# A change to a kernel

A Trainium2 kernel in Tile. Each change is traced through the code before it is run; then its result is given, and at the end why.

## The inputs

From the reference program:

~~~python
D_MODEL = 2048
BATCH = 1
SEQ = 256
DEPTH = 2
GRID_W = 64
CTX_LEN = 256
N_MIXERS = 3
EXPAND = 2
D_BRANCH = EXPAND * D_MODEL
FNET_GROUPS = 16
FNET_GROUP_DIM = D_BRANCH // FNET_GROUPS
ATTN_HEAD_DIM = 64
ATTN_Q_HEADS = D_BRANCH // ATTN_HEAD_DIM
ATTN_KV_HEADS = 8
ATTN_GROUP = ATTN_Q_HEADS // ATTN_KV_HEADS
WINDOW = 128
ATTN_BLOCK = 128
ROPE_BASE = 10000.0
GMLP_CHUNK = 128
GMLP_GROUPS = 16
GMLP_GROUP_DIM = D_BRANCH // GMLP_GROUPS
EPS = 1e-6
NEG_INF = -1e30
kernel_name = 'hybrid_fnet_swa_gmlp_prefix_dit'
_drawn_inputs = setup_inputs
def setup_inputs(seed: int = 0) -> dict:
    key = jax.random.key(seed)
    ks = jax.random.split(key, 18)
    n_of = [len(range(m, DEPTH, N_MIXERS)) for m in range(N_MIXERS)]
    kvw2 = 2 * ATTN_KV_HEADS * ATTN_HEAD_DIM
    def nrm(k, shape, s):
        return jax.random.normal(k, shape, jnp.float32) * s
    return {
        'x': nrm(ks[0], (BATCH, SEQ, D_MODEL), 1.0),
        'c': nrm(ks[1], (BATCH, D_MODEL), 1.0),
        'ctx': nrm(ks[2], (BATCH, CTX_LEN, D_MODEL), 1.0),
        'c_ctx': nrm(ks[3], (D_MODEL,), 1.0),
        'norm_g': 1.0 + nrm(ks[4], (DEPTH, D_MODEL), 0.02),
        'ada_w': nrm(ks[5], (DEPTH, D_MODEL, 3 * D_MODEL), 0.5 * D_MODEL ** -0.5),
        'ada_b': nrm(ks[6], (DEPTH, 3 * D_MODEL), 0.02),
        'w_out': nrm(ks[7], (DEPTH, D_BRANCH, D_MODEL), D_BRANCH ** -0.5),
        'fnet_w_in': nrm(ks[8], (n_of[0], D_MODEL, 2 * D_BRANCH), D_MODEL ** -0.5),
        'fnet_w_mix': nrm(ks[9], (n_of[0], FNET_GROUPS, FNET_GROUP_DIM, FNET_GROUP_DIM), FNET_GROUP_DIM ** -0.5),
        'attn_w_in': nrm(ks[10], (n_of[1], D_MODEL, 2 * D_BRANCH + kvw2), D_MODEL ** -0.5),
        'attn_sink': nrm(ks[11], (n_of[1], ATTN_Q_HEADS), 0.5),
        'gmlp_w_in': nrm(ks[12], (n_of[2], D_MODEL, 3 * D_BRANCH), D_MODEL ** -0.5),
        'gmlp_w_s': nrm(ks[13], (n_of[2], GMLP_GROUPS, GMLP_CHUNK, GMLP_CHUNK), GMLP_CHUNK ** -0.5),
        'gmlp_b_s': 1.0 + nrm(ks[14], (n_of[2], GMLP_GROUPS, GMLP_CHUNK), 0.02),
        'gmlp_ln_g': 1.0 + nrm(ks[15], (n_of[2], D_BRANCH), 0.02),
        'gmlp_ln_b': nrm(ks[16], (n_of[2], D_BRANCH), 0.02),
        'final_g': 1.0 + nrm(ks[17], (D_MODEL,), 0.02),
    }
def setup_inputs(seed=0):
    import zlib
    import numpy as np
    out = dict(_drawn_inputs(seed))
    spreads = {}
    factors = {'ctx': 4.084, 'norm_g': 8.0, 'ada_b': 4.499, 'attn_sink': 8.0, 'final_g': 2.823}
    for name, (base, spread) in spreads.items():
        noise = np.random.default_rng([zlib.crc32(name.encode()), seed]).standard_normal(out[name].shape)
        drawn = base * np.exp(spread * noise) if base else spread * noise
        out[name] = __import__('jax').numpy.asarray(drawn.astype(out[name].dtype))
    for name, factor in factors.items():
        out[name] = (out[name] * factor).astype(out[name].dtype)
    return out
~~~

## The kernel

This version passes the check below. Parts that the changes do not touch are left out, as marked.

~~~python
from contextlib import ExitStack, contextmanager, nullcontext
import numpy as np
import concourse.bass as bass
import concourse.tile as tile
from concourse import mybir
from concourse._compat import with_exitstack
from concourse.masks import make_identity
F32 = mybir.dt.float32
F32R = mybir.dt.float32r
F16 = mybir.dt.float16
AF = mybir.ActivationFunctionType
ALU = mybir.AluOpType
AX = mybir.AxisListType
P = 128
D = 2048
KT = D // P
DB = 4096
NB = DB // P
N = 256
# ... lines 20 to 26 left out
def tile_dit(ctx: ExitStack, tc: tile.TileContext, a: dict, out: bass.AP):
    nc = tc.nc
    V, S, PE, GP = nc.vector, nc.scalar, nc.tensor, nc.gpsimd
    const = ctx.enter_context(tc.tile_pool(name="const", bufs=1))
    rawp = ctx.enter_context(tc.tile_pool(name="raw", bufs=3))
    wsp = ctx.enter_context(tc.tile_pool(name="ws", bufs=6))
# ... lines 33 to 38 stand in the diff
        t = rawp.tile([P, D], F32, tag="raw", name="raw")
        n = src.shape[-1]
        last_dma[0] = (q or nc.sync).dma_start(t[:, :n], src).ins
        return t
    last_dma = [None]
    def act(dt=F32):
        return actp.tile([P, 512], dt, tag="act", name="act")
# ... lines 46 to 49 left out
    last_cast, last_sub = [None], [None]
    def split(h, l, src, eng=V):
        last_cast[0] = S.copy(h, src).ins
        last_sub[0] = eng.tensor_tensor(l, src, h.bitcast(F32), op=ALU.subtract).ins
    def half_split(t, i):
        h = wsp.tile([P, 1024], F32R, tag="ws", name="wh")
        l = wsp.tile([P, 1024], F32R, tag="ws", name="wl")
        split(h, l, t[:, i * 1024 : (i + 1) * 1024])
# ... lines 58 to 60 left out
    def squares(t, c):
        for i in range(2):
            junk = actp.tile([P, 1024], BF16, tag="act", name="sq")
# ... lines 64 to 84 left out
        V.tensor_scalar(s.bitcast(I32), s.bitcast(I32), 23, None, op0=ALU.logical_shift_left)
# ... lines 86 to 89 left out
        V.tensor_scalar(x, s.bitcast(I32), n, None, op0=ALU.logical_shift_right)
        return x
    def weight_scale(b, ea):
        x, up, dn = tiny(I32), tiny(), tiny()
        V.tensor_scalar(x, all_sum(b).bitcast(I32), 24, 23, op0=ALU.logical_shift_right, op1=ALU.logical_shift_left)
        V.tensor_scalar(up.bitcast(I32), x, -1.0, 204.0 * 2**23, op0=ALU.mult, op1=ALU.add)
        V.tensor_scalar(dn.bitcast(I32), x, ea, 2.0**23, op0=ALU.add, op1=ALU.max)
        return up, dn
    def col_sum(cols):
        t = tiny()
        V.tensor_reduce(t, cols, axis=AX.X, op=ALU.add)
        return as_b(t)
    def sum_scale(b):
        s, x, up = tiny(), tiny(I32), tiny()
        V.tensor_scalar(s, all_sum(b), 2.0**-70, None, op0=ALU.max)
        V.tensor_scalar(x, s.bitcast(I32), 24, 23, op0=ALU.logical_shift_right, op1=ALU.logical_shift_left)
        V.tensor_scalar(up.bitcast(I32), x, -1.0, 204.0 * 2**23, op0=ALU.mult, op1=ALU.add)
        return x, up
    def split16(t, i, up):
        w = wsp.tile([P, 2, 1024], F16, tag="ws", name="wf")
        src = t[:, i * 1024 : (i + 1) * 1024]
        last_cast[0] = S.activation(w[:, 0], src, AF.Copy, scale=up).ins
        last_sub[0] = V.scalar_tensor_tensor(w[:, 1], src, up, w[:, 0], op0=ALU.mult, op1=ALU.subtract).ins
        return w[:, 0], w[:, 1]
    def ws_split(t):
        return [half_split(t, i) for i in range(2)]
    def mm3(o, wh, wl, xh, xl, start, stop):
        PE.matmul(o, wh, xh, start=start, stop=False)
        PE.matmul(o, wh, xl, start=False, stop=False)
        return PE.matmul(o, wl, xh, start=False, stop=stop).ins
    def rsqrt(pool, src, w, tag, ahead=None, high=None):
# ... lines 121 to 129 left out
        V.tensor_tensor(t, r, r, op=ALU.mult)
# ... lines 131 to 133 left out
        V.scalar_tensor_tensor(r, t, 1.5, r, op0=ALU.add, op1=ALU.mult)
# ... lines 135 to 160 left out
        m = wsp.tile([P, 8, 127], F32, tag="ws", name="wm")
        fold_end[0] = V.tensor_tensor(m, v[:, :, 0, :], v[:, :, 1, :], op=ALU.subtract).ins
        if g < 2:
            t = wsp.tile([P, 8, 127], F32, tag="ws", name="wp")
# ... lines 165 to 173 left out
        l = wfp.tile([P, 8, 127], F32R, tag="wf", name=f"w{nm}l")
        h = wfp.tile([P, 8, 127], F32R, tag="wf", name=f"w{nm}h")
# ... lines 176 to 192 left out
    sx = sta.enter_context(tc.tile_pool(name="sx", reuse_waits="tile", bufs=1))
    with tc.tile_pool(name="st", reuse_waits="tile", bufs=1, side="right") as st:
# ... lines 195 to 202 left out
        sxd = std.enter_context(tc.tile_pool(name="sxd", reuse_waits="tile", bufs=1, side="right"))
# ... lines 204 to 214 left out
        def raw_st(src, until, slots=7, kind=None):
            slot = min([r for r in ring[:slots] if kind in (None, r[0])], key=lambda r: r[1])
# ... lines 217 to 267 left out
                hl = [wsp.tile([P, 1024], F32R, tag="ws", name=n_) for n_ in ("xh", "xl")]
# ... lines 269 to 307 left out
        def u_step(g, nm, k):
# ... lines 309 to 317 left out
            wh, wl = wu[g][k // 8][nm]
# ... lines 319 to 340 left out
        units = {2: (4, 5, 6), 3: (7, 8), 4: (9, 10, 11), 5: (12, 13), 6: (14, 15)}
# ... lines 342 to 391 left out
        wfp = us.enter_context(tc.tile_pool(name="wfp", reuse_waits="tile", bufs=8))
# ... lines 393 to 403 left out
        ua = us.enter_context(tc.tile_pool(name="ua", reuse_waits="tile", bufs=2))
# ... lines 405 to 408 left out
            mt = wsp.tile([P, 2, GD], F32, tag="ws", name="mt")
# ... lines 410 to 435 left out
        wsr = wsp.tile([P, 512], F32, tag="ws", name="wsr")
# ... lines 437 to 449 left out
        spw = wsp.tile([P, 1024], F32R, tag="ws", name="spw")
# ... lines 451 to 484 left out
            l = wsp.tile([P, 8, 127], F32R, tag="ws", name=f"w{nm}l")
            h = wsp.tile([P, 8, 127], F32R, tag="ws", name=f"w{nm}h")
# ... lines 487 to 493 left out
            m = wsp.tile([P, 8, 127], F32, tag="ws", name="wm")
# ... lines 495 to 538 left out
    up = us.enter_context(tc.tile_pool(name="up", reuse_waits="tile", bufs=2))
# ... lines 540 to 553 left out
    def h_scale(b):
        x = exponent(all_sum(b), 23)
        V.tensor_scalar(ea, x, -91.0, 2.0**23, op0=ALU.add, op1=ALU.mult)
        up = up_by(x, 268.0)
        for t in (gs0, sh0):
            V.tensor_scalar(t, t, up, None, op0=ALU.mult)
    for g in range(G):
# ... lines 561 to 617 left out
        def part(xs, ks=range(KT)):
# ... lines 619 to 621 left out
            for k in ks:
                for nm, c0, c1 in xs:
                    wh, wl = w[k // 8][nm]
# ... lines 625 to 652 left out
        def mix(g=g, mh=mh, ml=ml, ph=ph, pl=pl, pqh=pqh, pql=pql, sp=sp):
            for db in range(2):
# ... lines 655 to 665 left out
                ft = up.tile([P, 2, N], F32, tag="ft", name="ft")
# ... lines 667 to 682 left out
    def ada_jobs():
        for pieces in ((0,), (1, 2, 3)):
            for kh in range(2):
# ... lines 686 to 690 left out
                order = [(i, fg) for i in pieces for fg in range(8)]
                if kh == 1 and len(pieces) == 3:
                    thirds = [(3, fg) for fg in range(8)]
                    order = order[:4] + [o for pair in zip(order[4:12], thirds) for o in pair] + order[12:16]
                if True:
                    for i, fg in order:
                        for f in range(2):
                            q = slice(f * 1024, f * 1024 + 1024)
                            if f == 0:
                                wf = adat.tile([P, 1024], F32, tag="zr", name="zr", bufs=2)
                                nc.sync.dma_start(wf, a["adw"][i, kh, fg][:, q])
                            else:
                                wf = wsp.tile([P, 1024], F32, tag="ws", name="wa")
# ... lines 704 to 713 left out
    adat = lay0.enter_context(tc.tile_pool(name="adat", bufs=1))
# ... lines 715 to 720 left out
    ek, upk, dnk, kw = (keepc[:, c : c + 1] for c in range(4))
# ... lines 722 to 751 left out
    def half_scale(sw, sums_):
        x, up = sum_scale(sums_[0])
# ... lines 754 to 762 left out
    with tc.tile_pool(name="yp", reuse_waits="tile", bufs=32) as ypool:
        ys = []
# ... lines 765 to 783 left out
        def y_split0(i):
            for j in range(2):
                k = i % 16 * 2 + j
                if k < 28:
                    if i < 16:
                        t = (ypool if k > 1 else actp).tile([P, 1024], F16, tag="y" if k > 1 else "act", name="y")
                        h, l, up = t[:, 0:512], t[:, 512:1024], ysc[:, 1:2]
# ... lines 791 to 793 left out
                else:
                    h, l, up = act(F32R), act(F32R), osc[i // 16][1]
# ... lines 796 to 798 left out
        if True:
# ... lines 800 to 810 left out
            zt, sc, sb = {}, {}, {4 + i: as_b(nrm[:, 38 + 2 * i : 40 + 2 * i]) for i in range(2)}
# ... lines 812 to 817 left out
            for kg in range(4):
# ... lines 819 to 828 left out
                for j in range(4):
                    k = kg * 4 + j
                    wh, wl = w[j // 2]
# ... lines 832 to 840 left out
            for b in range(4, NB):
# ... lines 842 to 851 left out
                for k in range(KT):
# ... lines 853 to 865 left out
                    wh, wl = w[k // 8]
# ... lines 867 to 906 left out
        def h1_scale():
# ... lines 908 to 912 left out
            up = up_by(x, 268.0)
# ... lines 914 to 920 left out
        for i in range(32):
# ... lines 922 to 952 left out
            with tc.issue_after(last_sub[0]):
                for _ in range(ada_rate.get(i, 1)):
                    next(ada)
            edge = kg in (0, 15)
            for j, b in [(j, b) for b in range(8) for j in range(2)] if edge else [(j, b) for j in range(2) for b in range(8)]:
                q = slice(b * P, (b + 1) * P)
# ... lines 959 to 964 left out
                with tc.issue_after(st_end[0]) if last else nullcontext():
                    e = mm3(o[b], w[j][0][:, q], w[j][1][:, q], *yy[i, j], kg + j == 0, kg * 2 + j == NB - 1)
# ... lines 967 to 970 left out
    x1d = dram.tile([2, P, D], F32, name="x1d")
    gated = dram.tile([1, D], F32, name="gated")
# ... lines 973 to 989 left out
    V.tensor_tensor(r4l, r4, r4h.bitcast(F32), op=ALU.subtract)
# ... lines 991 to 998 left out
        for c, tb in ((0, 0), (0, 1), (1, 0), (1, 1), (2, 0)):
            x1_turn(tb, c)
    r_ps = [psum()[:, 0:N] for _ in range(2)]
# ... lines 1002 to 1007 left out
    l1c = ctx.enter_context(tc.tile_pool(name="l1c", reuse_waits="tile", bufs=1))
# ... lines 1009 to 1014 left out
    def roped(dst, src, tb, pool, tag="rt", eng=V, tab=rope):
        t2 = pool.tile([P, 512], F32, tag=tag, name="rt")
        sv = src.rearrange("p (h d) -> p h d", d=64)
        eng.tensor_tensor(dst.rearrange("p (h d) -> p h d", d=64), sv, tab[:, 0, tb, :].unsqueeze(1).broadcast_to([P, 8, 64]), op=ALU.mult)
        s4 = src.rearrange("p (h a t i) -> p h a t i", a=2, t=2, i=16)
        t4 = t2.rearrange("p (h a t i) -> p h a t i", a=2, t=2, i=16)
        sn = tab[:, 1, tb, :].rearrange("p (a t i) -> p a t i", a=2, t=2)
# ... lines 1022 to 1028 stand in the diff
        ksc = h1p.tile([P, 7], F32, name="ksc", bufs=1)
        kx, ku, hdn = (ksc[:, c : c + 1] for c in (4, 5, 6))
        sqs1 = h1p.tile([P, 8, 2], F32, name="sqs1", bufs=1)
        ident16 = h1p.tile([P, P], F16, name="ident16", bufs=1)
        S.copy(ident16, ident)
        kT = []
        with tc.tile_pool(name="kvp", reuse_waits="tile", bufs=2) as kvp:
            ends = []
            oner = kvp.tile([P, P], F32R, name="oner", bufs=1)
            S.activation(oner, ident, AF.Identity, bias=1.0, scale=0.0)
            for k in range(KT):
                if k % 2 == 0:
                    zx.append(h1p.tile([P, 1024], F16, tag="h1", name="hzx"))
                z2 = zx[k // 2][:, k % 2 * 512 : k % 2 * 512 + 512], kvp.tile([P, 512], F16, tag="hz", name="hz", bufs=16)
                t = kvp.tile([P, 512], F32, tag="ht", name="ht")
                for s in range(2):
                    q = slice(s * N, (s + 1) * N)
                    h, l = (z2[s][:, c : c + N] for c in (0, N))
                    V.scalar_tensor_tensor(t[:, q], x1[k][:, q], gsz[:, k, s : s + 1], r_bc1[:, q] if k else r_ps[s], op0=ALU.mult, op1=ALU.mult)
                    with tc.issue_after(a_end) if (k, s) == (0, 1) else nullcontext():
                        a_ = S.activation(h, t[:, q], AF.Identity, bias=shz[:, k, s : s + 1]).ins
                    with tc.issue_after(e) if (k, s) == (0, 1) else nullcontext():
                        e = V.scalar_tensor_tensor(l, t[:, q], shz[:, k, s : s + 1], h, op0=ALU.add, op1=ALU.subtract).ins
# ... lines 1052 to 1059 left out
                hz.append(z2)
            scn = kvp.tile([P, 27], F32, name="scn", bufs=1)
            def sums2(act_only):
                for n in range(len(pend)):
                    t, c = pend.pop(0)
# ... lines 1065 to 1068 left out
            def loads2(n):
                for j in [next(scans1) for _ in range(n)]:
# ... lines 1071 to 1073 left out
            o = [[psum() for _ in range(2)] for _ in range(4)]
            for kg in range(8):
                with tc.issue_after(ends[max(kg * 2 - 1, 0)][0] if kg else sq_end[0]), tc.issue_after(ends[max(kg * 2 - 1, 0)][1]):
                    if kg:
                        wr = raw(a["wkv"][kg])
                    w = []
                    for i in range(2):
                        w.append(split16(wr, i, upk) if kg or i else w0)
                        with tc.issue_after(last_cast[0]), tc.issue_after(ends[min(kg * 4 + i * 2 + 1, 15)][0]):
# ... lines 1083 to 1086 left out
                if kg == 7:
                    with tc.issue_after(last_sub[0]):
                        V.tensor_scalar(rope, rope, dnk, None, op0=ALU.mult)
                        V.tensor_scalar(hdn, dnk, 0.5, None, op0=ALU.mult)
                for j in range(2):
                    k = kg * 2 + j
                    wh, wl = w[j]
                    for tb in range(4):
                        zt, c = hz[k][tb // 2], tb % 2 * P
                        for kv in range(2):
                            q = slice(kv * 512, (kv + 1) * 512)
                            mm3(o[tb][kv], zt[:, c : c + P], zt[:, N + c : N + c + P], wh[:, q], wl[:, q], k == 0, k == KT - 1)
# ... lines 1099 to 1141 left out
        def layer1_f32(sl):
# ... lines 1143 to 1155 left out
                n = rawp.tile([P, D], F32, tag="raw", name="raw")
# ... lines 1157 to 1162 left out
            def head(h, r, q, kT, v, oo):
                pT = wsp.tile([P, 4, N], F32, tag="ws", name="pT")
                for tb in range(2):
# ... lines 1166 to 1170 left out
                    S.activation(p, o, AF.Exp, bias=m[:, 0:1], scale=-1.0, accum_out=m[:, 1:2])
# ... lines 1172 to 1179 left out
                for kb in range(4):
                    PE.matmul(oo, v[:, kb], pT[:, kb], start=kb == 0, stop=kb == 3)
            for hk in range(8):
                oq = [psum() for _ in range(2)]
                for kg in range(4):
                    w = raw(a["wq"][hk, kg])
                    for k in range(kg * 4, kg * 4 + 4):
                        for tb in range(2):
                            PE.matmul(oq[tb], hT[:, k, tb * P : (tb + 1) * P], w[:, k % 4 * 512 : k % 4 * 512 + 512], start=k == 0, stop=k == KT - 1)
                qT = wsp.tile([P, 4, N], F32, tag="ws", name="qT")
                for tb in range(2):
                    qr = act()
                    roped(qr, oq[tb], tb, actp, "act", tab=tab)
                    o = psum()
                    for j in range(4):
                        PE.transpose(o[:, j * P : (j + 1) * P], qr[:, j * P : (j + 1) * P], ident)
                    S.copy(qT[:, :, tb * P : (tb + 1) * P], o.rearrange("p (j c) -> p j c", j=4))
                two = actp.tile([P, 4, 2, 64], F32, tag="act", name="two")
                for i in range(2):
                    V.tensor_copy(two[:, :, i], kv[0][:, :, hk * 64 : hk * 64 + 64])
# ... lines 1200 to 1204 left out
                for j in range(4):
                    b = hk * 4 + j
                    oo, oz = psum()[:, 0:N], psum()[:, 0:N]
                    for hh in range(2):
                        r = slice(hh * 64, hh * 64 + 64)
                        head(2 * b + hh, r, qT[:, j], kT, kv[1][:, :, hk * 64 : hk * 64 + 64], oo[r])
                    w = raw(a["wz1"][b])
                    for k in range(KT):
                        PE.matmul(oz, w[:, k * P : (k + 1) * P], hT[:, k], start=k == 0, stop=k == KT - 1)
                    t = act()[:, 0:N]
                    S.activation(t, oz, AF.Tanh, scale=0.5)
                    V.scalar_tensor_tensor(t, t, 1.0, oz, op0=ALU.add, op1=ALU.mult)
                    V.scalar_tensor_tensor(yT[:, b], oo, 0.5, t, op0=ALU.mult, op1=ALU.mult)
            row = raw(gated.broadcast_to([P, D]))
            for nm, kn, c0, cn in (("wo1a", 4, 0, 1), ("wo1b", 2, 512, 2), ("wo1c", 4, 1536, 1)):
                o = [[psum() for _ in range(cn)] for _ in range(2)]
                for kg in range(NB // kn):
                    w = wsp.tile([P, 1024], F32, tag="ws", name="w"), wsp.tile([P, 1024], F32, tag="ws", name="w")
# ... lines 1223 to 1229 left out
                for tb in range(2):
                    for c in range(cn):
                        q = slice(c0 + c * 512, c0 + c * 512 + 512)
# ... lines 1233 to 1235 left out
            row = raw(a["fg"].broadcast_to([P, D]))
            for tb in range(2):
                n = rawp.tile([P, D], F32, tag="raw", name="raw")
                S.activation(n, xt[tb], AF.Square, accum_out=s1[:, tb : tb + 1])
                V.scalar_tensor_tensor(xt[tb], xt[tb], rsqrt(sl, s1[:, tb : tb + 1], 1, f"t{tb}"), row, op0=ALU.mult, op1=ALU.mult)
                nc.sync.dma_start(out[tb * P : (tb + 1) * P], xt[tb])
        y1 = []
        raw1, fin = [None], []
# ... lines 1244 to 1250 stand in the diff
                if n % 2 == 0:
# ... lines 1252 to 1264 stand in the diff
            def out_scale():
                V.tensor_reduce(yq[:, 18:19], yq[:, 0:12], axis=AX.X, op=ALU.add)
                o = psum()
                for c, i, st in ((0, 16, True), (0, 17, False), (1, 18, True)):
                    PE.matmul(o[:, c : c + 1], ones.broadcast_to([P, P]), yq[:, i : i + 1], start=st, stop=i > 16)
                V.tensor_scalar(yq[:, 28:30], o[:, 0:2], 2.0**-70, None, op0=ALU.max)
                V.tensor_scalar(yq[:, 20:22].bitcast(I32), yq[:, 28:30].bitcast(I32), 24, 23, op0=ALU.logical_shift_right, op1=ALU.logical_shift_left)
                V.tensor_scalar(yq[:, 22:24].bitcast(I32), yq[:, 20:22].bitcast(I32), -1.0, 204.0 * 2**23, op0=ALU.mult, op1=ALU.add)
                V.tensor_tensor(ub, uw, uy, op=ALU.mult)
# ... lines 1274 to 1280 stand in the diff
                    yf[j * 2 + i] = t[:, i * N : i * N + N], t[:, 512 + i * N : 512 + i * N + N]
            def y_parts(k):
                return yf[k] if k < 24 else (yh[k][:, 0:N], yh[k][:, N : 2 * N])
            def w_scaled(t, i):
                h, l = (wsp.tile([P, 1024], F32R, tag="ws", name=n_) for n_ in ("wh", "wl"))
                src = t[:, i * 1024 : (i + 1) * 1024]
                last_cast[0] = S.activation(h, src, AF.Copy, scale=ub).ins
                last_sub[0] = V.scalar_tensor_tensor(l, src, ub, h.bitcast(F32), op0=ALU.mult, op1=ALU.subtract).ins
                return h, l
            def o1_step(k, os_, wh, wl):
                while len(yh) <= min(k + 4, NB - 1) and (len(yh) < 28 or fin):
                    y_split(len(yh))
# ... lines 1293 to 1299 stand in the diff
                    PE.transpose(o[:, tb * P : (tb + 1) * P], kr[tb][:, hp * P : (hp + 1) * P], ident)
                t = act()
                S.activation(t, o, AF.Copy, scale=ku)
                kT.append(t)
            def d_turn(half):
# ... lines 1305 to 1307 left out
                V.tensor_scalar(dsc[:, half * 4 : half * 4 + 4], o[:, 0::P], dnk, dnk, op0=ALU.mult, op1=ALU.mult)
            def prep_kk(hk):
                kkh = at.tile([P, 512], F16, tag="kkh", name="kkh")
                kkl = at.tile([P, 512], F16, tag="kkl", name="kkl")
                b = (hk % 2) * 64
                src = kT[hk // 2][b : b + 64, :]
                for c in (0, 64):
                    S.copy(kkh[c : c + 64, :], src)
# ... lines 1316 to 1340 stand in the diff
                if hk:
                    nc.sync.dma_start_transpose(qt[:, :, tb, :], f)
                else:
                    pe_turn(qt, f, tb)
            def pe_turn(ft, f, tb):
                o = pp.tile([P, 8, P], F16, tag="ps", name="ps")
# ... lines 1347 to 1439 stand in the diff
                qt, sc = qq[hk]
                pt = {}
                mx, sm, es = (at.tile([P, 2, 2], F32, tag=n_, name=n_) for n_ in ("mx", "sm", "es"))
                so = {}
                for tb in range(2):
                    for hh in range(2):
                        so[hh, tb] = psum()
                    for n, (jj, kx_) in enumerate(((j, kkh), (4 + j, kkh), (j, kkl))):
                        for hh in range(2):
                            r = slice(hh * 64, hh * 64 + 64)
                            pe_last[0] = PE.matmul(so[hh, tb], qt[r, jj, tb, :], kx_[r, :], start=n == 0, stop=n == 2).ins
                    for hh in range(2):
                        o = so[hh, tb]
                        V.tensor_tensor_reduce(o, o, mask[:, tb, :], sc[:, tb : tb + 1], nsink[:, 2 * b + hh : 2 * b + hh + 1], ALU.add, ALU.min, mx[:, hh, tb : tb + 1])
                for tb in range(2):
                    for hh in range(2):
                        pt[hh, tb] = at.tile([P, 512], F32, tag="p", name="p", bufs=4)
# ... lines 1457 to 1462 stand in the diff
                fs = {}
                for tb in range(2):
                    for hh in range(2):
                        if b < 31:
                            f = at.tile([P, 1024], F16, tag="f", name="f", bufs=4)
                        else:
                            f = actp.tile([P, 1024], F16, tag="act", name="f")
                            fs[hh, tb] = f
                        s1 = sm[:, hh, tb : tb + 1]
                        fa = S.activation(f[:, 0:512], pt[hh, tb], AF.Copy, scale=s1).ins
# ... lines 1473 to 1530 stand in the diff
            nc.gpsimd.dma_start(gbc, gated.broadcast_to([P, D]))
            x2 = [[], []]
            def x2_load(c):
                for tb in range(2):
# ... lines 1535 to 1537 left out
            fg = fp.tile([P, D], F32, name="fg")
            nc.gpsimd.dma_start(fg, a["fg"].broadcast_to([P, D]))
            ss = fp.tile([P, 9], F32, name="ss")
            sum_end = [None]
            def evac(tb, cb, o, c0=0, c1=512, col=None, square=True):
                col = tb * 4 + cb if col is None else col
                q, qx = slice(cb * 512 + c0, cb * 512 + c1), slice(c0, c1)
# ... lines 1545 to 1551 left out
            with tc.issue_after(f_last[0]), tc.issue_after(f_last[1]):
                for j in range(3):
                    y_half(j)
            def first_rest():
                for k in range(28, NB, 2):
                    w = w1_next()
                    for i in range(2):
                        o1_step(k + i, oA, *(t[:, i * 512 : (i + 1) * 512] for t in w))
                S.activation(gbc[:, 512:], gbc[:, 512:], AF.Copy, scale=dn1)
                for tb in range(2):
                    evac(tb, 0, oA[tb])
            smp = [act() for _ in range(2)]
            for d, w in zip(smp, (a["wq"].rearrange("h g p c -> p (h g) c"), a["wz1"].rearrange("n p c -> p n c"))):
                nc.gpsimd.dma_start(d.rearrange("p (n c) -> p n c", c=16), w[:, :, 0:16])
            def check():
# ... lines 1567 to 1571 left out
                for j in range(12, 16):
                    S.activation(act(), y1[j], AF.Square, accum_out=yq[:, j : j + 1])
# ... lines 1574 to 1581 left out
                V.tensor_scalar(c[:, 2:3], c[:, 2:3], upk, upk, op0=ALU.mult, op1=ALU.mult)
                V.tensor_scalar(c[:, 3:4], o[:, 64:65], float(P), None, op0=ALU.is_equal)
                V.scalar_tensor_tensor(fine, c[:, 2:3], 2048.0, c[:, 3:4], op0=ALU.is_ge, op1=ALU.mult)
            o = [[psum() for _ in range(2)] for _ in range(2)]
            for kg in range(16):
                if kg == 2:
                    first_rest()
                t = raw(a["wo1b"][kg])
                with tc.issue_after((turned if kg else f_last)[0]), tc.issue_after((turned if kg else f_last)[1]):
                    w = [split16(t, i, uw) if kg < 12 else w_scaled(t, i) for i in range(2)]
                if kg + 3 < 12:
                    with tc.issue_after(last_cast[0]), tc.issue_after(last_sub[0]):
# ... lines 1594 to 1596 left out
                for j in range(2):
                    k = kg * 2 + j
                    wh, wl = w[j]
                    for tb in range(2):
                        for c in range(2):
                            q = slice(c * 512, (c + 1) * 512)
# ... lines 1603 to 1621 left out
                wide = rawp.tile([P, D], F32, tag="raw", name="wide")
# ... lines 1623 to 1689 left out
def _tables():
# ... lines 1691 to 1708 left out
    pos = np.stack([np.floor(tok / 64), tok % 64], 1)
# ... lines 1710 to 1720 left out
def _layout(i):
# ... lines 1722 to 1736 left out
    wf = i["fnet_w_in"][0]
# ... lines 1738 to 1776 left out
~~~

## The check

Each version is built for the chip and then run in the instruction-level simulator with its race detector on. The run must end, and the outputs must be finite and agree with the reference within bounds. A version can fail by a data race, a semaphore race, a deadlock, NaN or inf, wrong values, a read of memory that it has not written, or a refusal by the build. The simulator fills memory that was never written with NaN and refuses most reads of bytes that still belong to an earlier tile. Tile gives a tile its slot at its first write; tiles of one tag take their slots in the order in which the code first writes them, while other ready work may be reordered; a deadlock over slots is found when the kernel is built. The race detector takes semaphore waits and drains, with what follows from them, as order. Queue order serves between TensorE's matmuls and transposes, except in the row-tile case below; on another engine it does not order a compute instruction's write after an earlier compute instruction's read, whatever the distance. It also counts as data races, when nothing orders them, two engines on one PSUM bank and 32-partition quadrant, reads included; two matmuls from different row tiles of one tiling mode into one bank and quadrant; and two Pool instructions in which different Q7 cores both read or both write the same 16 partitions, the cores being counted from each operand's start partition. A wait on an engine's compute instruction covers its earlier compute instructions. Most reads of SBUF or PSUM bytes last written under another tensor's name are refused, padding included.

## Change 1, to the kernel above

~~~diff
--- before.py
+++ after.py
@@ -33,6 +33,7 @@
     actp = ctx.enter_context(tc.tile_pool(name="act", bufs=33))
     pp = ctx.enter_context(tc.tile_pool(name="ps", bufs=8, space=bass.MemoryType.PSUM))
     dram = ctx.enter_context(tc.tile_pool(name="dram", bufs=1, space=bass.MemoryType.DRAM))
+    sp_engine = mybir.EngineType.SP
     def psum():
         return pp.tile([P, 512], F32, tag="ps", name="ps")
     def raw(src, q=None):
@@ -1022,7 +1023,7 @@
         for t in range(2):
             eng.tensor_tensor(t4[:, :, :, t, :], s4[:, :, :, 1 - t, :], sn[:, :, t, :].unsqueeze(1).broadcast_to([P, 8, 2, 16]), op=ALU.mult)
         eng.tensor_tensor(dst, dst, t2, op=ALU.add)
-    with tc.tile_pool(name="h1", reuse_waits="tile", bufs=16) as h1p:
+    with tc.tile_pool(name="h1", reuse_waits="tile", bufs=12) as h1p:
         hz, zx = [], []
         v01, vs = [], []
         dsc = h1p.tile([P, 8], F32, name="dsc", bufs=1)
@@ -1244,7 +1245,6 @@
         oA, kg1, yh = [], [0], []
         with tc.tile_pool(name="at", reuse_waits="tile", bufs=2) as at:
             kk, qq, obs, szs = {}, {}, {}, {}
-            defer = []
             def w1_next():
                 n = kg1[0]
                 kg1[0] += 1
@@ -1252,13 +1252,13 @@
                     raw1[0] = raw(a["wo1a"][n // 2])
                 return half_split(raw1[0], n % 2)
             def y_split(k):
-                t = (h1p if k < 28 else fin[0]).tile([P, 512], F32R, tag="h1" if k < 28 else "ys", name="ys", bufs=16 if k < 28 else 4)
+                t = (h1p if k < 28 else fin[0]).tile([P, 512], F32R, tag="h1" if k < 28 else "ys", name="ys", bufs=12 if k < 28 else 4)
                 split(t[:, 0:N], t[:, N : 2 * N], y1[k // 2][:, (k % 2) * N : (k % 2 + 1) * N], GP if k < 24 else V)
                 yh.append(t)
-            ypairs, ynext, f_last = [], [0], []
+            ynext, f_last = [0], [None, None]
             uw, uy, ub, dn1 = (yq[:, c : c + 1] for c in (22, 23, 24, 25))
-            def y_sums(n, i):
-                while ynext[0] < min(n, len(ypairs)) and ypairs[ynext[0]] <= i - 2:
+            def y_sums(n):
+                while ynext[0] < n:
                     j = ynext[0]
                     ynext[0] += 1
                     S.activation(act(), y1[j], AF.Square, accum_out=yq[:, j : j + 1])
@@ -1274,7 +1274,7 @@
                 V.tensor_scalar(dn1.bitcast(I32), yq[:, 20:21].bitcast(I32), yq[:, 21:22].bitcast(I32), -27.0 * 2**23, op0=ALU.add, op1=ALU.add)
             yf = {}
             def y_half(j):
-                t = h1p.tile([P, 1024], F16, tag="h1", name="yf", bufs=16)
+                t = fin[0].tile([P, 1024], F16, tag="yf", name="yf", bufs=12)
                 S.activation(t[:, 0:512], y1[j], AF.Copy, scale=uy)
                 V.scalar_tensor_tensor(t[:, 512:1024], y1[j], uy, t[:, 0:512], op0=ALU.mult, op1=ALU.subtract)
                 for i in range(2):
@@ -1293,7 +1293,7 @@
                 for tb in range(2):
                     r = mm3(os_[tb], yh[k][:, tb * P : (tb + 1) * P], yh[k][:, N + tb * P : N + (tb + 1) * P], wh, wl, k == 0, k == NB - 1)
                 return r
-            slot, turned = [0], [None, None]
+            turned = [None, None]
             def k_turn(hp):
                 o = psum()
                 for tb in range(4):
@@ -1316,25 +1316,23 @@
                 for c in (0, 64):
                     (GP if hk else V).tensor_tensor(kkl[c : c + 64, :], src, kkh[b : b + 64, :], op=ALU.subtract)
                 kk[hk] = (kkh, kkl)
-            def finish_q(hk, oq):
+            def q_squares(hk, oq):
                 sq = at.tile([P, 2, 3], F32, tag="sq", name="sq")
+                qt = at.tile([P, 8, 2, P], F16, tag="qt", name="qt")
+                qq[hk] = qt, sq[:, :, 2]
+                qw[hk] = oq, sq, [act(), act()]
                 for tb in range(2):
                     S.activation(act(), oq[tb], AF.Square, scale=dnk, accum_out=sqs1[:, hk, tb : tb + 1])
-                x, up, sc = (sq[:, :, c] for c in range(3))
-                qr = [act(), act()]
-                roped(qr[0], oq[0], 0, actp, "act")
+            def q_scale(hk):
+                x, up, sc = (qw[hk][1][:, :, c] for c in range(3))
                 V.tensor_scalar(x, sqs1[:, hk], 2.0**-70, None, op0=ALU.max)
                 V.tensor_scalar(x.bitcast(I32), x.bitcast(I32), 24, 23, op0=ALU.logical_shift_right, op1=ALU.logical_shift_left)
                 V.tensor_scalar(up.bitcast(I32), x.bitcast(I32), -1.0, 204.0 * 2**23, op0=ALU.mult, op1=ALU.add)
-                roped(qr[1], oq[1], 1, actp, "act")
                 V.tensor_scalar(sc.bitcast(I32), x.bitcast(I32), kx.bitcast(I32), -30.0 * 2**23 - 2.0**31, op0=ALU.add, op1=ALU.add)
-                if hk:
-                    prep_kk(hk)
-                qt = at.tile([P, 8, 2, P], F16, tag="qt", name="qt")
-                qq[hk] = qt, sc
-                for tb in range(2):
-                    defer.append((slot[0], lambda tb=tb: q_parts(hk, tb, qt, qr[tb], up[:, tb : tb + 1])))
-            def q_parts(hk, tb, qt, qr, up):
+            def q_rope(hk, tb):
+                roped(qw[hk][2][tb], qw[hk][0][tb], tb, actp, "act")
+            def q_parts(hk, tb):
+                qt, qr, up = qq[hk][0], qw[hk][2][tb], qw[hk][1][:, tb, 1:2]
                 f = actp.tile([P, 1024], F16, tag="act", name="fq")
                 S.activation(f[:, 0:512], qr, AF.Copy, scale=up)
                 V.scalar_tensor_tensor(f[:, 512:1024], qr, up, f[:, 0:512], op0=ALU.mult, op1=ALU.subtract)
@@ -1347,93 +1345,90 @@
                 for j in range(8):
                     pe_last[0] = PE.transpose(o[:, j, :], f[:, j * P : (j + 1) * P], ident16).ins
                 return (S.copy if tb == 0 else V.tensor_copy)(ft[:, :, tb, :], o).ins
-            def units():
-                order = [("q", 0)]
-                for hk in range(8):
-                    if hk < 7:
-                        order.append(("q", hk + 1))
-                    order += [("z", b) for b in range(hk * 4, hk * 4 + 4)]
-                for kind, n in order:
+            pe_last, chain = [None], {}
+            @contextmanager
+            def in_order():
+                traced = nc.cur_bb.bb.instructions
+                n = len(traced)
+                yield
+                for i in traced[n:]:
+                    if i.engine in (last_cast[0].engine, last_sub[0].engine, sp_engine):
+                        if i.engine in chain:
+                            tc.add_manual_dep(i, chain[i.engine], mybir.DependencyInfo(mybir.DependencyClass.NoSync, mybir.DependencyReason.DATA), reason="issue_after")
+                        chain[i.engine] = i.name
+            order = [("q", 0)]
+            for hk in range(8):
+                if hk < 7:
+                    order.append(("q", hk + 1))
+                order += [("z", b) for b in range(hk * 4, hk * 4 + 4)]
+            srcs = [(kind, n, i) for kind, n in order for i in range(4 if kind == "q" else 1)]
+            ulist = [(kind, n, i * 2 + j) for kind, n, i in srcs for j in range(2)] + [("o", n, 0) for n in range(14)]
+            wq_, rt, wt, oq_, oz_ = {}, {}, {}, {}, {}
+            def load(r):
+                if r < len(srcs):
+                    kind, n, i = srcs[r]
+                    rt[r] = raw(a["wq"][n, i] if kind == "q" else a["wz1"][n])
+                elif r < len(srcs) + 7:
+                    rt[r] = raw(a["wo1a"][r - len(srcs)])
+            def wtile(j, w, dt):
+                if j % 4 == 3:
+                    return at.tile([P, w], dt, tag="wx", name="wx", bufs=2)
+                return wsp.tile([P, w], dt, tag="ws", name="wf")
+            def cast(r):
+                if r < len(srcs):
+                    h, l = wtile(r, D, F16), wtile(r, D, F16)
+                    last_cast[0] = S.activation(h, rt[r], AF.Copy, scale=upk).ins
+                    wt[r] = h, l
+            def sub(r):
+                if r < len(srcs):
+                    h, l = wt[r]
+                    last_sub[0] = V.scalar_tensor_tensor(l, rt[r], upk, h, op0=ALU.mult, op1=ALU.subtract).ins
+                    load(r + 3)
+            def o_split(u):
+                n = ulist[u][1]
+                h, l = (wtile(n, 1024, F32R) for _ in range(2))
+                split(h, l, rt[len(srcs) + n // 2][:, n % 2 * 1024 : n % 2 * 1024 + 1024])
+                wt["o", n] = h, l
+                if n % 2:
+                    load(len(srcs) + n // 2 + 3)
+            def emit_unit(p):
+                if p >= len(ulist):
+                    return
+                kind, n, i = ulist[p]
+                with tc.issue_after(pe_last[0]) if pe_last[0] else nullcontext():
+                    if kind == "o":
+                        if n == 0:
+                            oA.extend([psum(), psum()])
+                        h, l = wt.pop(("o", n))
+                        for j in range(2):
+                            pe_last[0] = o1_step(n * 2 + j, oA, *(t[:, j * 512 : (j + 1) * 512] for t in (h, l)))
+                        return
+                    h, l = (t[:, p % 2 * 1024 : p % 2 * 1024 + 1024] for t in wt[p // 2])
                     if kind == "q":
-                        oq = []
-                        for kg in range(4):
-                            for i in range(2):
-                                yield kind, n, kg * 2 + i, oq
+                        if i == 0:
+                            oq_[n] = [psum(), psum()]
+                        for j in range(2):
+                            k = i * 2 + j
+                            q = slice(j * 512, (j + 1) * 512)
+                            for tb in range(2):
+                                t = hz[k][0]
+                                pe_last[0] = mm3(oq_[n][tb], t[:, tb * P : (tb + 1) * P], t[:, N + tb * P : N + (tb + 1) * P], h[:, q], l[:, q], k == 0, k == KT - 1)
                     else:
-                        oz = []
-                        for i in range(2):
-                            yield kind, n, i, oz
-                for k in range(14):
-                    yield "o", k, 0, None
-            ulist = list(units())
-            raws1 = {}
-            pos = [0]
-            def prep(u):
-                kind, n, i, _ = u
-                if kind == "o":
-                    return w1_next()
-                src = (kind, n, i // 2)
-                if src not in raws1:
-                    raws1[src] = raw(a["wq"][n, i // 2] if kind == "q" else a["wz1"][n])
-                return split16(raws1[src], i % 2, upk)
-            ready = {}
-            pe_last = [None]
-            def emit_unit():
-                if pos[0] >= len(ulist):
-                    return
-                u = ulist[pos[0]]
-                if pos[0] not in ready:
-                    ready[pos[0]] = prep(u)
-                if pos[0] + 1 < len(ulist):
-                    ready[pos[0] + 1] = prep(ulist[pos[0] + 1])
-                w = ready.pop(pos[0])
-                pos[0] += 1
-                kind, n, i, o = u
-                if kind == "o":
-                    if n == 0:
-                        oA.extend([psum(), psum()])
-                    for j in range(2):
-                        pe_last[0] = o1_step(n * 2 + j, oA, *(t[:, j * 512 : (j + 1) * 512] for t in w))
-                    return
-                wh, wl = w
-                if kind == "q":
-                    if i == 0:
-                        o += [psum(), psum()]
-                    if (n, i) == (0, 4):
-                        with tc.issue_after(last_cast[0]):
-                            prep_kk(0)
-                    for j in range(2):
-                        k = i * 2 + j
-                        q = slice(j * 512, (j + 1) * 512)
-                        for tb in range(2):
+                        if (n % 2, i) == (0, 0):
+                            oz_[n // 2] = psum()
+                        o = oz_[n // 2][:, n % 2 * N : n % 2 * N + N]
+                        for k in range(i * 8, i * 8 + 8):
+                            q = slice((k % 8) * P, (k % 8 + 1) * P)
                             t = hz[k][0]
-                            pe_last[0] = mm3(o[tb], t[:, tb * P : (tb + 1) * P], t[:, N + tb * P : N + (tb + 1) * P], wh[:, q], wl[:, q], k == 0, k == KT - 1)
-                    if i == 7:
-                        finish_q(n, o)
-                else:
-                    if i == 0:
-                        o.append(psum())
-                    for k in range(i * 8, i * 8 + 8):
-                        q = slice((k % 8) * P, (k % 8 + 1) * P)
-                        t = hz[k][0]
-                        pe_last[0] = mm3(o[0][:, 0:N], wh[:, q], wl[:, q], t[:, 0:N], t[:, N : 2 * N], k == 0, k == KT - 1)
-                    if i == 1:
-                        th = at.tile([P, N], F32, tag="th", name="th", bufs=3)
-                        zs = o[0][:, 0:N]
-                        S.activation(th, zs, AF.Tanh, scale=hdn)
-                        V.scalar_tensor_tensor(th, th, 1.0, zs, op0=ALU.add, op1=ALU.mult)
-                        szs[n] = th
-                        emit_y(n)
-            ydone = set()
-            def emit_y(blk):
-                if blk not in szs or (blk, 1) not in obs or blk in ydone:
-                    return
-                ydone.add(blk)
-                if blk % 2 == 0:
-                    y1.append(act())
-                V.scalar_tensor_tensor(y1[blk // 2][:, (blk % 2) * N : (blk % 2 + 1) * N], obs[blk, 1], dsc[:, blk // 4 : blk // 4 + 1], szs.pop(blk), op0=ALU.mult, op1=ALU.mult)
-                if blk % 2:
-                    ypairs.append(slot[0] // 2)
+                            pe_last[0] = mm3(o, h[:, q], l[:, q], t[:, 0:N], t[:, N : 2 * N], k == 0, k == KT - 1)
+            def gate(m):
+                th = at.tile([P, 512], F32, tag="th", name="th", bufs=2)
+                S.activation(th, oz_[m], AF.Tanh, scale=hdn)
+                V.scalar_tensor_tensor(th, th, 1.0, oz_.pop(m), op0=ALU.add, op1=ALU.mult)
+                szs[m] = th
+            def emit_y(m):
+                y1.append(act())
+                V.scalar_tensor_tensor(y1[m], obs.pop(m), dsc[:, m // 2 : m // 2 + 1], szs.pop(m), op0=ALU.mult, op1=ALU.mult)
             def stage_s(b):
                 hk, j = b // 4, b % 4
                 kkh, kkl = kk[hk]
@@ -1457,6 +1452,7 @@
                         S.activation(pt[hh, tb], so[hh, tb], AF.Exp, bias=mx[:, hh, tb : tb + 1], scale=-1.0, accum_out=sm[:, hh, tb : tb + 1])
                 for hh in range(2):
                     S.activation(es[:, hh], mx[:, hh], AF.Exp, bias=sink[:, 2 * b + hh : 2 * b + hh + 1])
+                yield
                 V.scalar_tensor_tensor(sm, sm, 1.0 / PS, es, op0=ALU.mult, op1=ALU.add)
                 V.reciprocal(sm, sm)
                 ft = [at.tile([P, 8, 2, P], F16, tag="ft", name="ft", bufs=4) for _ in range(2)]
@@ -1473,58 +1469,106 @@
                         f_last[:] = fa, V.scalar_tensor_tensor(f[:, 512:1024], pt[hh, tb], s1, f[:, 0:512], op0=ALU.mult, op1=ALU.subtract).ins
                         if b < 31:
                             nc.sync.dma_start_transpose(ft[hh][:, :, tb, :], f)
-                return ft, fs
+                yield ft, fs
             def stage_o(blk, pair):
                 hk = blk // 4
-                oo = psum()[:, 0:N]
+                if blk % 2 == 0:
+                    obs[blk // 2] = psum()
+                oo = obs[blk // 2][:, blk % 2 * N : blk % 2 * N + N]
                 steps = [(kb, c, j) for kb in range(4) for c, j in ((0, kb), (64, kb), (0, 4 + kb))]
                 for n, (kb, c, j) in enumerate(steps):
                     for hh, ft in enumerate(pair):
                         pe_last[0] = PE.matmul(oo[hh * 64 : hh * 64 + 64, :], v01[kb][:, hk, c : c + 64], ft[:, j, :, :].rearrange("p t q -> p (t q)"), start=n == 0, stop=n == len(steps) - 1).ins
-                obs[blk, 1] = oo
-                emit_y(blk)
-            first = 11
-            for i in range(first):
-                emit_unit()
-                if i == 2:
+            qw = {}
+            for r in range(3):
+                load(r)
+            for r in range(6):
+                cast(r)
+                sub(r)
+                emit_unit(r * 2)
+                if r == 1:
                     for hp in range(4):
                         k_turn(hp)
-                if i == 5:
+                if r == 2:
                     for half in range(2):
                         d_turn(half)
-            while defer:
-                defer.pop(0)[1]()
-            def filler(n):
-                for _ in range(n):
-                    j = slot[0]
-                    slot[0] += 1
-                    with tc.issue_after(pe_last[0]):
-                        emit_unit()
-                    if defer and defer[0][0] + 2 < j:
-                        defer.pop(0)[1]()
+                    with tc.issue_after(last_cast[0]):
+                        prep_kk(0)
+                emit_unit(r * 2 + 1)
+                if r == 3:
+                    q_squares(0, oq_[0])
+                    q_rope(0, 0)
+                    q_scale(0)
+                    q_rope(0, 1)
+            for tb in range(2):
+                q_parts(0, tb)
+            cast(6)
+            sub(6)
+            cast(7)
+            def split_for(p, n):
+                for u in range(p, p + n):
+                    if u < 128 and u % 2 == 0:
+                        cast(u // 2)
+                        sub(u // 2)
+                    elif 128 <= u < len(ulist):
+                        o_split(u)
             pts = {}
             for b in range(33):
-                if b % 4 == 0:
-                    while defer:
-                        defer.pop(0)[1]()
-                y_sums(12, 2 * b if b < 30 else 99)
-                if b == 31:
-                    out_scale()
-                if b < 32:
-                    with tc.issue_after(pe_last[0]):
-                        pts[b] = stage_s(b)
-                filler(4 if b < 32 else 1)
-                if b:
-                    ft, fs = pts.pop(b - 1)
-                    if fs:
+                p = 12 + 4 * b
+                hk = b // 4
+                with in_order():
+                    if b % 4 in (2, 3) and b < 32:
+                        gate(hk * 2 + b % 4 - 2)
+                    if b == 31:
+                        out_scale()
+                    if b < 32:
                         with tc.issue_after(pe_last[0]):
-                            for (hh, tb), f in fs.items():
-                                turned[tb] = pe_turn(ft[hh], f, tb)
-                        filler(1)
-                    with tc.issue_after(pe_last[0]):
-                        stage_o(b - 1, ft)
-                if b == 32:
-                    filler(1)
+                            st_ = stage_s(b)
+                            next(st_)
+                    if b % 2 and b > 2:
+                        emit_y((b - 3) // 2)
+                    if p < 128:
+                        sub(p // 2 + 1)
+                    if b < 32:
+                        pts[b] = next(st_)
+                    if b % 4 == 1 and hk < 7:
+                        q_squares(hk + 1, oq_[hk + 1])
+                        q_rope(hk + 1, 0)
+                    while len(yh) < min((p - 128) * 2 + 12, 28):
+                        y_split(len(yh))
+                    if p + 4 < 128:
+                        cast(p // 2 + 2)
+                        sub(p // 2 + 2)
+                    else:
+                        split_for(p + 4, 2)
+                    if b % 4 == 1 and hk < 7:
+                        q_scale(hk + 1)
+                        q_rope(hk + 1, 1)
+                    if b % 4 == 2 and hk < 7:
+                        q_parts(hk + 1, 0)
+                        q_parts(hk + 1, 1)
+                    if p + 4 < 128:
+                        cast(p // 2 + 3)
+                    else:
+                        split_for(p + 6, 2)
+                    if b % 4 == 3 and hk < 7:
+                        prep_kk(hk + 1)
+                    if b % 2 and 4 < b < 28:
+                        y_sums(min((b - 3) // 2, 12))
+                    for u in range(4 if b < 32 else 1):
+                        emit_unit(p + u)
+                    if b:
+                        ft, fs = pts.pop(b - 1)
+                        if fs:
+                            with tc.issue_after(pe_last[0]):
+                                for (hh, tb), f in fs.items():
+                                    turned[tb] = pe_turn(ft[hh], f, tb)
+                            emit_unit(p + 1)
+                        with tc.issue_after(pe_last[0]):
+                            stage_o(b - 1, ft)
+                    if b == 32:
+                        emit_y(15)
+            kg1[0] = 14
         with tc.tile_pool(name="fin", reuse_waits="tile", bufs=1) as fp:
             fin.append(fp)
             gbc = fp.tile([P, D], F32, name="gbc")
~~~

### Trace

1. Hunks in diff order.
 - `sp_engine`: one name.
 - `h1` pool: `bufs` 16 to 12 (2 KiB per slot); `y_split` carries the same number.
 - `defer`, `slot` and `ypairs` go; `y_sums(n)` is bounded by its argument only.
 - `y_half`: its tiles move from tag `h1` to `yf` (12 × 2 KiB) in the `fin` pool.
 - `finish_q` becomes `q_squares`, `q_scale`, `q_rope`, `q_parts`; these touch `sq`, `qt`, `act`.
 - `units`/`prep`/`emit_unit` become `load`/`cast`/`sub`/`o_split`/`emit_unit(p)`, with `ws` and a new tag `wx` (2 × 4 KiB) in `at`.
 - `in_order` adds NoSync edges on ACT, DVE and SP.
 - `gate` and `emit_y` work per pair of blocks; `oz_[m]` and `obs[m]` share one PSUM bank per pair; `th` becomes 2 × 2 KiB.
 - `stage_s` becomes a generator, the main loop is rewritten, and `kg1[0] = 14` follows it.

2. Unit indices. `srcs` has 8·4 + 32 = 64 entries, so units 0..127 are q/z and 128..141 are "o". q0 is 0..7, q1 is 8..15, z0..3 are 16..23, q2 is 24..31; z28..31 are 120..127. Each source has two units, so `wt[p // 2]` and `p % 2 * 1024` pick the right half. The prologue issues 0..11; iteration b issues 12+4b..15+4b; b=31 issues 136..139; b=32 issues 140 and, after `pe_turn`, 141. No unit is lost.

3. Sources to weights. `load(0..2)` comes first, then `sub(r)` issues `load(r + 3)`. `cast(9)` at b=0 needs load 9, issued by `sub(6)`. At b=27 `cast(62)`, `sub(62)`, `cast(63)` run; at b=28 `sub(63)` precedes units 124..127. `sub(61..63)` load 64..66, and `o_split` for n=1,3,5,7 loads 67..70, which is `wo1a[0..6]`. Then `kg1[0] = 14` makes `first_rest` load `wo1a[7]`. Raw slots: 9, 10 and 11 are live together, which is 3; load 12 follows `sub(9)`. Closed.

4. `ws` and `wx`. Tiles of [P,2048] F16 and [P,1024] F32R are both 4096 bytes, so the slots fit. At b=0 pairs 6, 8, 9 lie in `ws` (6 tiles) and 7 in `wx`. At b=28, before units 124..127 are traced, pairs 62, n=0, n=1 fill `ws`, and n=2 needs two more; n=3 needs the `wx` slots of 63. Is this a cycle? n=2 stalls ACT until units 124 and 125 release 62. Those PE instructions need `wt[62]`, cast and subtracted at b=27, a bank for `oz_[15]`, and `pe_last`. `in_order` chains only ACT, DVE and SP, so PE runs past the stalled copy. n=3 likewise waits for units 126 and 127, whose `sub(63)` is earlier in the DVE chain. At b=29, n=4 waits for unit 128, whose inputs are n=0 (b=28) and `yh[0..1]`, traced before. The same shift holds at b=30 and 31. No cycle.

5. `h1` with 12 slots. Eight `zx` tiles live until units 126/127. `y_split` reaches 4 at b=28, 12 at b=29, 20 at b=30, 28 at b=31. With four slots otherwise free, `yh[0..3]` fit at once; `yh[4..11]` take `zx` slots after b=28; `yh[12..19]` take those of `yh[0..7]`, read by units 128..131. If left-out lines hold four more slots under this tag, `yh[0]` waits for units 126/127, and `yh[8]` for unit 128; both depend only on work traced before the stall (n=0 is traced at b=28). The `while` in `o1_step` adds nothing up to k=27: k=7 asks for more than 11 and has 12; at k=24..27 `len(yh) < 28 or fin` is false. `yh[27]` reads `y1[13]`, written at b=29. Closed both ways.

6. PSUM banks.
 - b=4: `oq_[2]` 2, `obs[1]` 1, scores 4: 7.
 - b=29: `oz_[14]`, `oz_[15]`, `obs[13]`, scores 4: 7; `emit_y(13)` frees one and the exps free the scores before `oA` takes two.
 - b=30: `gate(14)` comes first and frees `oz_[14]`, leaving `oz_[15]`, `oA` 2, `obs[14]`, scores 4: exactly 8.
 - b=31: `gate(15)` frees one; `oA` 2, `obs[14]`, `out_scale`'s tile, scores 4: 8, every release being earlier in the chains.
 - b=32: `oA` 2, `obs[15]`, four turns: 7.

 No bank waits on a later instruction.

7. Two groups in one bank. z(2m) fills columns 0..255 and closes before z(2m+1) starts with `start` at k == 0. Does that clear the first half? The Trainium skill's PSUM page states that `first_mm` clears bits, not data, over the bank and quadrants, so only an open group would lose its sum. `obs[m]` is alike: `stage_o(2m)` finishes an iteration before `stage_o(2m+1)`, and the two `hh` halves lie in different quadrants. Values stay right. No engine reads either bank between the groups: `gate(0)` at b=2 follows units 16..19 of b=1, and `emit_y(0)` at b=3 follows `stage_o(1)` of b=2.

8. Gates and outputs. `gate` runs for m=0,1 at b=2,3, up to m=14,15 at b=30,31. `emit_y(m)` runs at b=2m+3, m=15 at b=32. At b=3 `th` holds m=0 and 1, its two slots; `emit_y(0)` frees one, `emit_y(1)` at b=5, before `gate(2)` at b=6. `dsc[:, m // 2]` equals the old `blk // 4`. Each `scalar_tensor_tensor` here has one PSUM tensor input (`oz_` or `obs`), which VectorE may read. Legal.

9. Query path. `q_squares(1)` at b=1 follows units 8..15, `q_parts(1)` at b=2, `prep_kk(1)` at b=3, all before `stage_s(4)`. `oq_[7]` is units 104..111, finished at b=24; `q_squares(7)` is at b=25. `qw[hk][1][:, tb, 1:2]` is the former `up[:, tb : tb + 1]`. `sq` and `qt` of hk+1 take slots of hk−1, already read. `ft` for b needs `stage_o(b-2)`, traced in b−1.

10. Scale sums. `y_sums` gives n=12 at b=27, when `y1[11]` (b=25) exists, so `yq[:, 0:12]` is written before `out_scale` at b=31. `y_half` runs after `fin.append(fp)` and its twelve tiles have twelve slots.

11. `in_order`. At exit `last_sub[0]` could be a GP instruction, because `y_split` uses `GP`. At b=28..31 `split_for` runs later with V and resets it; at b=32 no `y_split` runs. All edges point to earlier instructions, so among themselves they cannot form a cycle. `contextmanager` is imported. NoSync edges remove no wait.

12. Space. `at` gains 8 KiB (`wx`) + 1 KiB (`th`) while `h1` loses 8: net about 1 KiB. `fin` gains 24 KiB, 16 net, in place of a closed `at` of about 56 KiB (`ft` 16, `qt` 8, `p` 8, `f` 8, `wx` 8, `th` 4, keys 4). Printed `fin` tiles come to 48 KiB; lines 1535 to 1537 are left out, so the total cannot be formed.

13. Weighing. No certain fault appears. The riskiest new access is the `o_split` write of n=2 into a full `ws` at b=28; it is closed by units 124 and 125 needing only `wt[62]`, with PE outside the chain. Residual risks are the unseen space in `fin` and a slot stall in left-out `h1` or `act` users. The forecast is a pass.

Verdict before the run: it passes the check (chance of passing: 80 in 100).

### Result

The version passed the check.

## Why change 1 passed

A near version deadlocked:

~~~text
DeadlockException: Deadlock detected!
Tile wf_16257 (needed by I-16259, InstTensorCopy from kernel.py::53) is waiting for a slot of tag 'ws' of pool 'ws' (bufs=6); all of that tag's slots are held by wf_16061, wf_16062, wf_16065, wf_16066, wf_16071, wf_16072.
Tile raw_16265 (needed by I-16266, InstDMACopy from kernel.py::42) is waiting for a slot of tag 'raw' (without tag= or offset=, a tile's tag is its name) of pool 'raw' (bufs=3); all of that tag's slots are held by raw_16039, raw_16069, raw_16079.
If the tiles on a line above must be live at the same time, raise bufs= for their tag or give some of them another tag.
[cut]
~~~

From that version to this one:

~~~diff
--- before.py
+++ after.py
@@ -1535,4 +1535,6 @@
                         q_squares(hk + 1, oq_[hk + 1])
                         q_rope(hk + 1, 0)
+                    while len(yh) < min((p - 128) * 2 + 12, 28):
+                        y_split(len(yh))
                     if p + 4 < 128:
                         cast(p // 2 + 2)
@@ -1552,5 +1554,5 @@
                     if b % 4 == 3 and hk < 7:
                         prep_kk(hk + 1)
-                    if b % 2 and 4 < b < 28 or b == 31:
+                    if b % 2 and 4 < b < 28:
                         y_sums(min((b - 3) // 2, 12))
                     for u in range(4 if b < 32 else 1):
~~~

The easiest place to break is the first trip on which weights and operands of the last product compete: b=29, `o_split` for n=4. Pairs n=0, n=1 and n=2 hold all six `ws` slots (n=3 lies in `wx`), so the copy of n=4 waits until unit 128 has read n=0. Unit 128 also needs `yh[0]` and `yh[1]`, each made by an `S.copy` on the same ACT chain that `in_order` builds.

`while len(yh) < min((p - 128) * 2 + 12, 28):` keeps this right. It stands before the casts and gives 4, 12, 20 and 28 entries at b=28 to 31, so the copies for unit 128 precede n=4 in the chain.

The near version lacks those two lines. There the first `y_split` comes from `o1_step` inside unit 128, traced after n=4 to n=7, and the chain puts its copy behind the stalled one. The message fits: `wf_16257`, needed by an `InstTensorCopy`, faces three held pairs. That these are n=0, 1 and 2 is likely, as is that `raw_16265` is the load after n=5. The message does not name the missing `yh` copies.

The deciding rule comes from the code and the message: a copy waiting for a slot must not precede, in its engine's chain, work that the slot's release needs.

On a chip. No chip run of this version is shown, and a pass in the simulator leaves that open.

The trace in hindsight. The forecast was right. Step 4 decided it: n=4 "waits for unit 128, whose inputs are n=0 (b=28) and `yh[0..1]`, traced before"; step 5 supplied the counts 4, 12, 20, 28, which recount correctly.

Step 13 is false in "units 124 and 125 needing only `wt[62]`": they also need the `hz` tiles, the bank of `oz_[15]` and `pe_last`, the last two listed in step 4. It also ranks n=2 at b=28 as riskiest, while the near run stalled, likely, at n=4.

The space doubt of step 12 and the `h1` and `act` users left open in steps 5 and 13 rested on left-out lines; the pass settles them for the build and simulator.

To carry over. When a change chains an engine's instructions in traced order, check for each copy that waits on a full tag whether the reader that frees the slot needs another copy on that engine, and that this copy is traced earlier.
